# A change to a kernel

A Trainium2 kernel in raw Bass. Each change is traced through the code before it is run; then its result is given, and at the end why.

## The inputs

From the reference program:

~~~python
D_MODEL = 1024
BATCH = 1
SEQ = 512
DEPTH = 2
GRID_W = 64
CTX_LEN = 256
N_Q_HEADS = 8
N_KV_HEADS = 2
GQA_GROUP = N_Q_HEADS // N_KV_HEADS
HEAD_DIM = 128
ATTN_WIDTH = N_Q_HEADS * HEAD_DIM
KV_WIDTH = N_KV_HEADS * HEAD_DIM
ROPE_THETA = 10000.0
ROPE_FREQS = HEAD_DIM // 4
Q_BLOCK = 128
ATTN_SCALE = 1.0 / math.sqrt(HEAD_DIM)
GMLP_WIDTH = D_MODEL
GMLP_GROUPS = 4
GMLP_GROUP_DIM = GMLP_WIDTH // GMLP_GROUPS
CHUNK = 128
CONV_WIDTH = D_MODEL
CONV_KERNEL = 31
CONV_PAD = CONV_KERNEL // 2
N_BRANCHES = 3
D_FF = 4 * D_MODEL
EPS = 1e-6
Q_OFF = 0
K_OFF = Q_OFF + ATTN_WIDTH
V_OFF = K_OFF + KV_WIDTH
GU_OFF = V_OFF + KV_WIDTH
GV_OFF = GU_OFF + GMLP_WIDTH
CG_OFF = GV_OFF + GMLP_WIDTH
GATE_OFF = CG_OFF + 2 * CONV_WIDTH
IN_COLS = GATE_OFF + N_BRANCHES * D_MODEL
DEPTH_2 = 1
HEAD_DIM_2 = 64
GDN_HEADS = 6
GDN_CONV = 4
GDN_CHUNK = 64
GDN_WIDTH = GDN_HEADS * HEAD_DIM_2
NSA_HEADS = 6
NSA_KV_HEADS = 2
NSA_GROUP = NSA_HEADS // NSA_KV_HEADS
CMP_LEN = 32
WINDOW = 512
def setup_inputs(seed=0):
    out = dict(first_inputs(seed))
    for name, value in second_inputs(seed + 1).items():
        if name != "x":
            out[name + "_2"] = value
    return out
def setup_inputs(seed=0):
    import zlib
    import numpy as np
    out = dict(_drawn_inputs(seed))
    spreads = {}
    factors = {'ctx': 4.208,
     'q_norm_g': 8.0,
     'k_norm_g': 8.0,
     'conv_b': 7.147,
     'conv_norm_b': 8.0,
     'norm_mix_2': 5.479,
     'gdn_norm_2': 8.0,
     'nsa_q_norm_2': 8.0,
     'nsa_k_norm_2': 8.0,
     'cmp_pos_2': 6.276,
     'norm_ffn_2': 4.411}
    for name, (base, spread) in spreads.items():
        noise = np.random.default_rng([zlib.crc32(name.encode()), seed]).standard_normal(out[name].shape)
        drawn = base * np.exp(spread * noise) if base else spread * noise
        out[name] = __import__('jax').numpy.asarray(drawn.astype(out[name].dtype))
    for name, factor in factors.items():
        out[name] = (out[name] * factor).astype(out[name].dtype)
    return out
~~~

## The kernel

This version passes the check below. Parts that the changes do not touch are left out, as marked.

~~~python
from contextlib import ExitStack
import numpy as np
import concourse.bass as bass
from concourse import mybir
F32 = mybir.dt.float32
ALU = mybir.AluOpType
ACT = mybir.ActivationFunctionType
AX = mybir.AxisListType
P = 128
DM = 1024
KT = DM // P
TOK, CTX = 512, 256
NALL = TOK + CTX
MT, CT = TOK // P, CTX // P
AT = MT + CT
DEPTH = 2
HEADS, KVH, HD = 8, 2, 128
CONVK = 31
# ... lines 19 to 25 left out
    def __init__(self, sem, per_run, base=0):
        self.sem, self.per_run, self.base = sem, per_run, base
    def at(self, run, n):
        return self.sem, self.base + sum(self.per_run[:run]) + n
class Chain:
    def __init__(self, engine, sem):
        self.engine, self.sem, self.n, self.turn, self.per_turn = engine, sem, 0, 0, 0
    def link(self, instruction):
        instruction.then_inc(self.sem, 1)
        self.n += 1
        self.engine.wait_ge(self.sem, self.n + self.turn)
    def note(self, instruction):
        instruction.then_inc(self.sem, 1)
        self.n += 1
    def meet(self, back=0):
        self.engine.wait_ge(self.sem, self.n - back + self.turn)
    def enter(self, i, steps):
        self.turn, self.entry, self.steps = i * steps, self.n, steps
    def leave(self, turns):
        assert self.n - self.entry == self.steps, (self.n - self.entry, self.steps)
        self.turn, self.n = 0, self.entry + turns * self.steps
def build_program(nc, t, out):
    ctx = ExitStack()
    with ctx:
        def sbuf(name, shape, dt=F32):
            return ctx.enter_context(nc.sbuf_tensor("sb_" + name, shape, dt))
        def semaphore(name):
            return ctx.enter_context(nc.semaphore(name))
        def signal(name, *per_run, after=None):
            if after is not None:
                return Signal(after.sem, per_run, after.base + sum(after.per_run))
            return Signal(semaphore(name), per_run)
# ... lines 58 to 67 left out
        ident = sbuf("ident", [P, P])
# ... lines 69 to 74 left out
        cstate = sbuf("cstate", [P, 384])
# ... lines 76 to 82 left out
        psum = ctx.enter_context(nc.psum_tensor("psum", [P, 8 * 512], F32))
        mods = nc.dram_tensor("mods", (DEPTH, 2, 6 * DM), F32, kind="Internal").ap()
        def bank(b, n=512, at=0):
            return psum[:, b * 512 + at:b * 512 + at + n]
# ... lines 87 to 104 left out
        SN, SG, SY, SQ = 0, 6, 12, 24
# ... lines 106 to 176 left out
        BR = [KT] * (3 * DEPTH)
        s_bg_ps = signal("bg_ps", *BR)
        s_bg_sb = signal("bg_sb", *BR)
        s_bo_ps = signal("bo_ps", *BR)
        s_bo_sb = signal("bo_sb", *BR)
# ... lines 182 to 307 left out
        def mlp_act(fn, act, ch, run, add_pair=None, norm_pair=None):
# ... lines 309 to 338 left out
        def mlp_dve(dve, ch, run, into, early=None, before_last=None, add_pair=None, norm_pair=None):
# ... lines 340 to 343 left out
            def up_sums(e):
# ... lines 345 to 351 left out
                tt(s_[:, 2, :, :], a12, s_[:, 1, :, :], ALU.subtract).then_inc(s_w1_s.sem, 1)
            def token_sums():
# ... lines 354 to 356 left out
                tt(t_[:, 0, :, :], b12, b11, ALU.subtract).then_inc(s_ht_t.sem, 1)
                dve.wait_ge(*s_norm_hi.at(2 * run + 1, n))
                dve.wait_ge(*s_ht_t.at(run, 1))
                tt(t_[:, 1, :, :], b22, t_[:, 0, :, :], ALU.subtract).then_inc(s_ht_t.sem, 1)
                dve.wait_ge(*s_ht_t.at(run, 2))
                tt(t_[:, 2, :, :], t_[:, 1, :, :], b21, ALU.subtract).then_inc(s_ht_t.sem, 1)
                tt(b12, b22, b12, ALU.subtract).then_inc(s_ht_t.sem, 1)
            def down_sums(e):
# ... lines 365 to 371 left out
                tt(t_[:, 2, :, :], t_[:, 1, :, :], b21, ALU.subtract).then_inc(s_w2_t.sem, 1)
            def group_sums(e):
# ... lines 374 to 381 left out
                tt(s_[:, 2, :, :], a12, s_[:, 1, :, :], ALU.subtract).then_inc(s_hid_s.sem, 1)
# ... lines 383 to 461 left out
        def cols(w, c0, r0=0):
            v = w[r0:r0 + DM, :].rearrange("(t p) n -> p t n", p=P)
            return lambda i: v[:, :, bass.ds(c0 + i * COLS, COLS)]
        CH2 = 64
        NCH = TOK // CH2
        H2, D2, KV2 = 6, 64, 2
# ... lines 468 to 471 left out
        PJ_END = MT * PJW
# ... lines 473 to 477 left out
        hflat = ht[:, :, :].rearrange("p a b -> p (a b)")
# ... lines 479 to 484 left out
        conv_in = rc[:, PJ_END:PJ_END + 9 * XW].rearrange("p (c n) -> p c n", c=9)
        conv_out = ra[:, 0:9 * TOK].rearrange("p (c n) -> p c n", c=9)
        pj = rc[:, 0:PJ_END].rearrange("p (t n) -> p t n", t=MT)
# ... lines 488 to 495 stand in the diff
        lt, qkt = by_unit(rc[:, PJ_END:PJ_END + 3072]), by_unit(rc[:, PJ_END + 3072:PJ_END + 6144])
        lm = by_unit(kvflat)
        bt = by_unit(ktflat, 4)
        MASKS = ("prefix", "far", "near", "pair", "pair_t", "l2", "l4", "l8", "l16", "l32", "same", "first", "last")
        mask = {m: xtail[:, i * P:(i + 1) * P] for i, m in enumerate(MASKS)}
        levels = xtail[:, 5 * P:10 * P].rearrange("p (m n) -> p m n", m=5)
# ... lines 502 to 508 stand in the diff
        cmask = gflat[:, 128:256].rearrange("p (t n) -> p t n", t=MT)
        PAIRS = NSAH // 2
        hT = hflat[:, 0:9 * TOK].rearrange("p (g n) -> p g n", g=9)
        kcd = kvflat[:, 0:4 * TOK].rearrange("p (g n) -> p g n", g=4)
# ... lines 513 to 529 left out
        nsq = ring[:, 0, :, :].rearrange("p a b -> p (a b)")[:, 0:MT * 640].rearrange("p (t n) -> p t n", t=MT)
        nprobs = [rb[:, 1024 * i:1024 * (i + 1)].rearrange("p (e n) -> p e n", e=2) for i in range(3)]
        npt = [rb[:, 3072 + 1024 * i:4096 + 1024 * i].rearrange("p (e n) -> p e n", e=2) for i in range(2)]
# ... lines 533 to 538 stand in the diff
        s_cv_ps = signal("cv_ps", 9, after=s_att_s)
        s_cv_sb = signal("cv_sb", 9, after=s_att_e)
        s_pj_ps = signal("pj_ps", 16, after=s_att_t)
        s_pj_sb = signal("pj_sb", 16, after=s_att_pt)
        s_cv_done = signal("cv_done", 9, after=s_att_p)
        s_cv_act = signal("cv_act", 9, after=s_att_sb)
        s_tm_ps = signal("tm_ps", 9, after=s_att_o)
        s_tm_sb = signal("tm_sb", 9, after=s_bg_sb)
# ... lines 547 to 556 stand in the diff
        s_x_cm = signal("x_cm", 40)
        s_bt = signal("bt", 40)
        s_p1_ps = signal("p1_ps", 40)
        s_p1_sb = signal("p1_sb", 40)
# ... lines 561 to 571 stand in the diff
        s_s_up = signal("s_up", 9)
        s_par3 = signal("par3", 16 * 3)
        s_nt_ps = signal("nt_ps", 13)
# ... lines 575 to 609 left out
        def bc(ap, n):
            return ap.unsqueeze(2).to_broadcast([ap.shape[0], ap.shape[1], n])
        def rep(ap, r):
            return ap.unsqueeze(1).to_broadcast([ap.shape[0], r, ap.shape[1]])
        def by_head(ap):
            return ap.rearrange("p (h d) -> p h d", d=D2)
# ... lines 616 to 629 left out
        def second_pool(pool, ch, load):
# ... lines 631 to 652 left out
            pool.wait_ge(*s_nsa_rs.at(0, 1))
            for off, h, gain, at in NORMED:
                for i in range(MT):
# ... lines 656 to 662 stand in the diff
                for br, (off, h, gain, at) in enumerate(NORMED[1:]):
                    k_ = twice(by_head(pj[:, i, off:off + 2 * D2]))
                    g_ = rows2[:, gain:gain + D2].unsqueeze(1).unsqueeze(1).to_broadcast([P, 2, 2, D2])
                    last = pool.tensor_tensor(kdup[:, i, br, :].rearrange("p (h e d) -> p h e d", h=2, e=2), k_, g_,
# ... lines 667 to 669 left out
            pool.wait_ge(*s_s_up.at(0, NCH + 1))
# ... lines 671 to 674 left out
        def second_act(act, ch, fn, root, norm_root, norm_out):
# ... lines 676 to 689 left out
            for c in range(9):
                act.wait_ge(*s_tm_ps.at(0, c + 1))
                fn(qkv2[:, :, c * P:(c + 1) * P], bank(4 + c % 4).rearrange("p (t n) -> p t n", t=MT)).then_inc(s_tm_sb.sem, 1)
            act.wait_ge(*s_sm_dve.at(0, 1))
            fn(small[:, EY, :], small[:, AB, :], ACT.Exp, scale=-1.0).then_inc(s_sm_act.sem, 1)
            fn(rows2[:, R_AL:R_AL + 6], rows2[:, R_AL:R_AL + 6], ACT.Exp).then_inc(s_sm_act.sem, 1)
            fn(small[:, BETA, :].rearrange("p (t h) -> p t h", t=MT), pj[:, :, O_B:O_B + 6], ACT.Sigmoid).then_inc(s_sm_act.sem, 1)
            act.wait_ge(*s_sm_dve.at(0, 2))
            fn(small[:, LN_, :], small[:, UU, :], ACT.Ln).then_inc(s_sm_act.sem, 1)
            act.wait_ge(*s_sm_dve.at(0, 4))
            fn(small[:, EGC, :], small[:, GC, :], ACT.Exp)
            fn(small[:, EKD, :], small[:, KD, :], ACT.Exp)
            fn(glast[:, :, :], glast[:, :, :], ACT.Exp).then_inc(s_sm_act.sem, 1)
            act.wait_ge(*s_sm_dve.at(0, 5))
# ... lines 704 to 729 stand in the diff
                    act.wait_ge(*s_p1_ps.at(0, 8 * level + u + 1))
                    fn(lm[:, u, :, :], bank(u % 2, 384).rearrange("p (h n) -> p h n", h=3)).then_inc(s_p1_sb.sem, 1)
                def turned(u):
# ... lines 733 to 740 left out
                        turned(u - 1)
                if not last_level:
                    turned(7)
# ... lines 744 to 761 stand in the diff
                dst = kcd[:, g, :] if g < 4 else hT[:, g - 4, :]
                fn(dst, bank(g % 4), ACT.Copy, scale=D2 ** -0.5 if 4 <= g < 7 else 1.0).then_inc(s_nt_sb.sem, 1)
            fn(pj[:, :, O_GATE:O_GATE + 18], pj[:, :, O_GATE:O_GATE + 18], ACT.Sigmoid).then_inc(s_sm_act.sem, 1)
# ... lines 765 to 770 left out
            fn(ss[:, SQ:SQ + 24], ss[:, SQ:SQ + 24], ACT.Sqrt, scale=1.0 / D2, bias=eps[:, 0:1]).then_inc(s_sm_act.sem, 1)
            act.wait_ge(*s_sm_dve.at(0, 8))
            fn(ss[0:32, SY:SY + 2], ss[0:32, SY:SY + 2], ACT.Sqrt, scale=1.0 / D2, bias=eps[0:32, 0:1]).then_inc(s_sm_act.sem, 1)
            act.wait_ge(*s_cs_mx.at(0, 1))
            fn(csc, csc, ACT.Exp).then_inc(s_cs_e.sem, 1)
            act.wait_ge(*s_ct_ps.at(0, 1))
            fn(pcT[:, :, :], psum[0:32, 0:3072].rearrange("p (m n) -> p m n", m=24)).then_inc(s_ct_sb.sem, 1)
            def exps(u):
# ... lines 779 to 783 left out
                for e in range(2):
                    at = 2 * (u % 4) + e
                    last = fn(nprobs[u % 3][:, e, 0:n], bank(2 * (u % 2) + e, n), ACT.Exp,
                              bias=red[:, 2 * (u % 2) + e:2 * (u % 2) + e + 1], accum_out=ss[:, SQ + at:SQ + at + 1])
# ... lines 788 to 793 left out
            for u in range(NUNITS):
# ... lines 795 to 799 left out
                fn(npt[u % 2][:, :, 0:n], psum[:, 2048:3072].rearrange("p (e n) -> p e n", e=2)[:, :, 0:n]).then_inc(s_nt2_sb.sem, 1)
# ... lines 801 to 806 left out
            for k in range(2):
                act.wait_ge(*s_yc_ps.at(0, k + 1))
                fn(ycm[:, 6 + k, :], bank(4 + k), ACT.Copy, scale=vflat[:, 36 + k:37 + k]).then_inc(s_y_cm.sem, 1)
# ... lines 810 to 820 left out
        def second_pe(pe, take, turn, norm_turn, product, token_major):
# ... lines 822 to 828 left out
            for c in range(9):
# ... lines 830 to 834 left out
                if c == 1:
# ... lines 836 to 840 left out
                    turn(bank(6, 64), rb[0:64, 2432:2560]).then_inc(s_col2_ps.sem, 1)
# ... lines 842 to 844 left out
            for c in range(9):
# ... lines 846 to 850 left out
                for i in range(MT):
                    last = turn(bank(4 + c % 4, P, i * P), conv_out[:, c, i * P:(i + 1) * P])
# ... lines 853 to 855 left out
            for k, m in enumerate(("prefix", "same", "first", "last")):
                last = pe.matmul(bank(0, 24, 24 * k), mask[m], small[:, G, :], start=True, stop=True)
            last.then_inc(s_gs_ps.sem, 1)
# ... lines 859 to 887 stand in the diff
                for h in range(3):
                    last = turn(bank(u, P, h * P), lm[:, u, h, :])
                last.then_inc(s_lt_ps.sem, 1)
# ... lines 891 to 899 stand in the diff
                    pe.wait_ge(*s_x_cm.at(0, 8 * level + u + 1))
                    if u >= 2:
                        pe.wait_ge(*s_p1_sb.at(0, 8 * level + u - 1))
# ... lines 903 to 914 left out
                for u in range(8):
# ... lines 916 to 920 left out
                    for h in range(3):
                        last = pe.matmul(bank(2 + u % 3, P, h * P), lm[:, u, h, :], xit[:, u, h, :],
# ... lines 923 to 927 left out
                    turn_back(7)
            with pe.Fori(0, 4) as level:
                level_products(level, False)
# ... lines 931 to 969 stand in the diff
            pe.wait_ge(*s_cdup.at(0, 1))
            for g in range(13):
                if g == 4:
# ... lines 973 to 975 left out
                for i in range(MT):
                    last = turn(bank(g % 4, P, i * P), heads_slab(g, i))
# ... lines 978 to 1084 left out
            token_major(s_xw_ps, 0, s_x_mid_part, 4, MT, ycm, (),
                        after=lambda g: norm_turn(5, g - 6, xn_b) if g >= 6 else None)
# ... lines 1087 to 1089 left out
        def second_dve(dve, ch, norm_row, norm_out):
            tt, ts, stt = dve.tensor_tensor, dve.tensor_scalar, dve.scalar_tensor_tensor
            def sm(r):
                return small[:, r, :]
            def th(ap):
                return ap.rearrange("p (t h) -> p t h", t=MT)
            def copy(dst, src_):
                return dve.tensor_copy(dst, src_)
# ... lines 1098 to 1102 left out
            copy(vflat[:, 64:128], bank(6, 64)).then_inc(s_col2_sb.sem, 1)
# ... lines 1104 to 1116 left out
            stt(sm(AB), sm(XA), -1.0, sm(XA), op0=ALU.mult, op1=ALU.max).then_inc(s_sm_dve.sem, 1)
            dve.wait_ge(*s_sm_act.at(0, 1))
            ts(sm(UU), sm(EY), 1.0, None, ALU.add).then_inc(s_sm_dve.sem, 1)
            dve.wait_ge(*s_sm_act.at(0, 4))
            dve.wait_ge(*s_sm_dve.at(0, 2))
            ch.note(stt(sm(EY), sm(UU), 1.0, sm(EY), op0=ALU.subtract, op1=ALU.subtract))
            ch.link(dve.reciprocal(sm(KD), sm(UU)))
            ch.link(tt(sm(EY), sm(EY), sm(KD), ALU.mult))
            ch.link(tt(sm(LN_), sm(LN_), sm(EY), ALU.subtract))
            ch.link(stt(sm(LN_), sm(XA), 0.0, sm(LN_), op0=ALU.max, op1=ALU.add))
            ch.link(tt(th(sm(G)), th(sm(LN_)), rep(rows2[:, R_AL:R_AL + 6], MT), ALU.mult))
# ... lines 1128 to 1134 stand in the diff
            for i in range(MT):
                sq = ra[:, 768 * i:768 * (i + 1)]
                ch.link(tt(sq, qkv2[:, i, 0:768], qkv2[:, i, 0:768], ALU.mult))
                last = dve.tensor_reduce(ss[:, SQ + 12 * i:SQ + 12 * i + 12], by_head(sq), AX.X, ALU.add)
                ch.note(last) if i < MT - 1 else last.then_inc(s_sm_dve.sem, 1)
            dve.wait_ge(*s_sm_act.at(0, 6))
            ch.link(dve.reciprocal(rstd[:, SQ:SQ + 48], ss[:, SQ:SQ + 48]))
            for i in range(MT):
                q_ = rstd[:, SQ + 12 * i:SQ + 12 * i + 6]
                ch.link(ts(q_, q_, D2 ** -0.5, None, ALU.mult))
                last = tt(by_head(qkv2[:, i, 0:768]), by_head(qkv2[:, i, 0:768]),
                          bc(rstd[:, SQ + 12 * i:SQ + 12 * i + 12], D2), ALU.mult)
                ch.link(last) if i < MT - 1 else last.then_inc(s_qk2.sem, 1)
            dve.wait_ge(*s_qk2.at(0, 1))
            for i in range(MT):
                a = slice(6 * i, 6 * i + 6)
                ch.link(tt(by_head(kbe[:, i, :]), by_head(qkv2[:, i, 384:768]), bc(small[:, BETA, a], D2), ALU.mult))
                ch.link(tt(by_head(kbe[:, i, :]), by_head(kbe[:, i, :]), bc(small[:, EGC, a], D2), ALU.mult))
# ... lines 1153 to 1168 stand in the diff
            last.then_inc(s_qd2.sem, 1)
            dve.wait_ge(*s_nsa_sq.at(0, 1))
            dve.tensor_reduce(nss.rearrange("p (t h) -> p t h", t=MT), nsq.rearrange("p t (h d) -> p t h d", d=D2),
                              AX.X, ALU.add).then_inc(s_nsa_ss.sem, 1)
            dve.wait_ge(*s_lq.at(0, 8))
            for u in range(8):
                dve.wait_ge(*s_lt_sb.at(0, u + 1))
                ch.note(tt(xit[:, u, :, :], lt[:, u, :, :], rep(mask["pair_t"], 3), ALU.mult))
                ch.link(tt(xi[:, u, :, :], lm[:, u, :, :], rep(mask["pair"], 3), ALU.mult))
                ch.note(tt(xit[:, u, :, :], rep(ident[:, :], 3), xit[:, u, :, :], ALU.subtract))
                tt(xi[:, u, :, :], rep(ident[:, :], 3), xi[:, u, :, :], ALU.subtract).then_inc(s_x_cm.sem, 1)
            dve.wait_ge(*s_x_cm.at(0, 8))
            dve.wait_ge(*s_lt_sb.at(0, 8))
            with dve.Fori(0, 5) as level:
                def part(u):
                    if u >= 4:
                        dve.wait_ge(*s_p1_ps.at(0, 8 * level + u - 3))
                    tt(bt[:, u % 4, :, :], lt[:, u, :, :],
                           levels[:, level, :].unsqueeze(1).to_broadcast([P, 3, P]), ALU.mult).then_inc(s_bt.sem, 1)
                for u in range(4):
                    part(u)
                for u in range(8):
# ... lines 1191 to 1193 left out
                    tt(xit[:, u, :, :], xit[:, u, :, :], bank(2 + u % 3, 384).rearrange("p (h n) -> p h n", h=3),
                           ALU.subtract).then_inc(s_xx_sb.sem, 1)
            dve.wait_ge(*s_xx_sb.at(0, 40))
            dve.wait_ge(*s_p1_ps.at(0, 40))
            for i in range(MT):
                last = tt(by_head(kdec[:, i, :]), by_head(qkv2[:, i, 384:768]), bc(small[:, EKD, 6 * i:6 * i + 6], D2),
                          ALU.mult)
# ... lines 1201 to 1224 stand in the diff
                dve.wait_ge(*s_nt_sb.at(0, 2 + 2 * s))
                for par in range(2):
                    r = slice(D2 * par, D2 * par + D2)
# ... lines 1228 to 1235 left out
            for i in range(MT):
# ... lines 1237 to 1239 left out
                ch.note(last) if i < MT - 1 else last.then_inc(s_sm_dve.sem, 1)
            dve.wait_ge(*s_sm_act.at(0, 9))
            ch.link(dve.reciprocal(rstd[:, SQ:SQ + 24], ss[:, SQ:SQ + 24]))
            for i in range(MT):
# ... lines 1244 to 1247 left out
                ch.note(last) if i < MT - 1 else last.then_inc(s_sm_dve.sem, 1)
            dve.wait_ge(*s_hct_ps.at(0, 1))
            copy(hidT[:, :, :], bank(5, 256).rearrange("p (k n) -> p k n", k=2)).then_inc(s_hct_sb.sem, 1)
# ... lines 1251 to 1253 left out
            dve.tensor_reduce(ss[0:32, SY:SY + 2], by_head(ctmp), AX.X, ALU.add).then_inc(s_sm_dve.sem, 1)
# ... lines 1255 to 1262 left out
            copy(ckT[:, :, :], bank(7, 96).rearrange("p (g n) -> p g n", g=3)).then_inc(s_ckt_sb.sem, 1)
# ... lines 1264 to 1271 left out
            tt(sc, sc, bc(rstd[:, SQ + 24:SQ + 48], KEYS), ALU.subtract).then_inc(s_cs_mx.sem, 1)
# ... lines 1273 to 1282 left out
            tt(sc, sc, bc(rstd[:, SQ:SQ + 24], KEYS), ALU.mult).then_inc(s_cs_p.sem, 1)
            def peak(u):
                i, g, br = nsa[u]
                two = pair_banks(u)
# ... lines 1287 to 1291 left out
                ts(red[:, 2 * (u % 2):2 * (u % 2) + 2], r_, -1.0, None, ALU.mult).then_inc(s_ns_mx.sem, 1)
# ... lines 1293 to 1331 left out
        def _(sp):
            loaded = [0]
            def fetch(src, freed, width=COLS, sixteen=False, four=False):
# ... lines 1335 to 1338 left out
                dst = ring[:, slot, :, 0:width]
                if sixteen:
                    dst = ring[:, slot, :, :].rearrange("p a b -> p (a b)").rearrange("p (t n) -> p t n", t=16)
                if four:
                    dst = down_block(slot)
                sp.dma_start(dst, src).then_inc(wl[slot], 16)
# ... lines 1345 to 1406 left out
        def _(pool):
            ch = Chain(pool, chain_sem["pool"])
            def load(dst, src, name):
                pool.dma_start(dst, src).then_inc(name.sem, 16)
# ... lines 1411 to 1416 left out
            def late_load(k):
                l, block = late_source(k)
                w, _, _, bias = late_at(k)
# ... lines 1420 to 1436 left out
            for l in range(DEPTH):
# ... lines 1438 to 1463 left out
                for b in range(3):
                    run = 3 * l + b
                    for j in range(KT):
                        pool.wait_ge(*s_bo_sb.at(run, j + 1))
# ... lines 1468 to 1500 left out
        def _(act):
            ch = Chain(act, chain_sem["act"])
            def fn(out_, in_, f=ACT.Copy, **kw):
                return act.activation(out_, in_, f, **kw)
            def root(at, n, width, name):
                fn(ss[:, at:at + n], ss[:, at:at + n], ACT.Sqrt, scale=1.0 / width, bias=eps[:, 0:1]).then_inc(name.sem, 1)
# ... lines 1507 to 1509 left out
            def norm_out(run, part, k):
# ... lines 1511 to 1513 left out
                for j in range(4):
                    last = fn(ht[:, j, i * P:(i + 1) * P], bank(2 * (k % 2), P, j * P), ACT.Identity,
                              scale=fused[:, part, j, v:v + 1], bias=modc[:, 2 * part, j, v:v + 1])
# ... lines 1517 to 1521 left out
            def drain(name, l, out_name, out_of, base, f, after=None):
# ... lines 1523 to 1529 left out
            def attention(l):
                us = units(l)
                def exps(u):
# ... lines 1533 to 1536 left out
                    fn(probs[u % 3][:, 0:nk * P], bank(2 * (u % 2), nk * P), ACT.Exp,
                           scale=HD ** -0.5, bias=red[:, u % 2:u % 2 + 1],
                           accum_out=red[:, 2 + u % 2:3 + u % 2]).then_inc(s_att_e.sem, 1)
                heads = [u for u in range(len(us)) if us[u][4]]
                def head(o):
                    h, col = us[heads[o]][0:2]
# ... lines 1543 to 1567 left out
            def conv_silu(l):
                for j in range(KT):
                    act.wait_ge(*s_normed.at(l, j + 1))
                    for v, (a, m) in enumerate(streams(l)):
                        last = fn(u_cm[:, j, a:a + m], conv_slot(j, v * (TOK + 2 * PAD), m), ACT.Silu,
                                  scale=vec[:, j, CONVK + 3:CONVK + 4], bias=vec[:, j, CONVK + 4:CONVK + 5])
                    last.then_inc(s_conv_cm.sem, 1)
            def gates_out(l, b, j):
                run = 3 * l + b
                act.wait_ge(*s_bg_ps.at(run, j + 1))
# ... lines 1578 to 1591 left out
            for l in range(DEPTH):
# ... lines 1593 to 1627 left out
                for h in range(HEADS + KVH):
                    act.wait_ge(*s_qk_ps.at(l, h + 1))
                    dst = q_cm[:, h, :] if h < HEADS else kt[:, h - HEADS, :]
# ... lines 1631 to 1637 left out
                drain(s_cgb_ps, l, s_cgb_sb, lambda j, v, a, m: conv_slot(j + 1, PAD + v * (TOK + 2 * PAD), m),
                      4, ACT.Sigmoid)
                for b in range(3):
                    run = 3 * l + b
                    for c in range(2):
# ... lines 1643 to 1655 left out
                        for j in range(4 * c, 4 * c + 4):
# ... lines 1657 to 1663 left out
                            last.then_inc(s_bo_sb.sem, 1)
# ... lines 1665 to 1690 left out
        def _(pe):
# ... lines 1692 to 1697 left out
            def turn(out_, in_):
                k = in_.shape[0]
                return pe.transpose(out_, in_, ident[0:k, 0:k])
# ... lines 1701 to 1766 left out
            def attention(l):
                us = units(l)
                heads = [u for u in range(len(us)) if us[u][4]]
                def scores(u):
                    h, col, _, tiles, _ = us[u]
# ... lines 1772 to 1783 left out
                def head(u):
                    h, col, _, tiles, _ = us[u]
# ... lines 1786 to 1814 left out
            for l in range(DEPTH):
# ... lines 1816 to 1845 left out
                for b in range(2):
                    token_major(s_qkv_ps, l, s_qkv_sb, b * n, n, ht, [s_cols_ready.at(l, 1)] if b == 0 else (),
                                after=qkv_late)
# ... lines 1849 to 1852 left out
                channel_major(s_gu_ps, l, s_gu_sb, 2, 0, ht, l, [s_vec_sb.at(0, 1)] if l else (),
                              after=(lambda j: late(LATE0 + j)) if l == 0 else None)
# ... lines 1855 to 1886 left out
                for b, rhs in enumerate((u_cm, q_cm, u_cm)):
# ... lines 1888 to 1896 left out
                    for c in range(2):
                        if b == 2 and c:
                            pass
                        elif b == 2:
                            channel_major(s_bg_ps, run, s_bg_sb, 1, 4, ht, l, [s_bg_sb.at(run - 1, KT), s_mean_sb.at(l, 1)])
                            slot = take()
                            for j in range(4, KT):
# ... lines 1904 to 1906 left out
                                product(4 + 2 * (j % 2), slot, j % 4, ht, streams(l)).then_inc(s_bg_ps.sem, 1)
# ... lines 1908 to 1932 left out
                pe.wait_ge(*s_bo_sb.at(3 * l + 2, KT))
                token_major(s_y_ps, l, s_y_sb, n, n, acc, (),
                            after=lambda g: norm_turn(2 * l + 1, g - n - 2, y_tm) if g >= n + 2 else None)
# ... lines 1936 to 1940 left out
        def _(dve):
            ch = Chain(dve, chain_sem["dve"])
            tt, ts, stt = dve.tensor_tensor, dve.tensor_scalar, dve.scalar_tensor_tensor
            def reciprocal(at, n):
                ch.link(dve.reciprocal(rstd[:, at:at + n], ss[:, at:at + n]))
            def norm_row(run, i, k, rows):
                dve.wait_ge(*s_norm_rms.at(run, k + 1))
                reciprocal(SN + i, 1)
                ts(rows[:, i, :], x[:, i, :], rstd[:, SN + i:SN + i + 1], None, ALU.mult).then_inc(s_norm_xn.sem, 1)
# ... lines 1950 to 1970 left out
            def softmax(l):
                us = units(l)
                def peak(u):
# ... lines 1974 to 1976 left out
                    ts(red[:, u % 2:u % 2 + 1], red[:, 6 + u % 2:7 + u % 2], -(HD ** -0.5), None, ALU.mult).then_inc(s_att_mx.sem, 1)
                peak(0)
                peak(1)
                for u in range(len(us)):
# ... lines 1981 to 1984 left out
                    ts(pr, pr, red[:, 4 + u % 2:5 + u % 2], None, ALU.mult).then_inc(s_att_p.sem, 1)
                    if u + 2 < len(us):
                        peak(u + 2)
            def normalise_heads(l):
# ... lines 1989 to 1993 left out
                for u, (b, i) in enumerate(tiles):
                    heads = 4 if b < 2 else KVH
# ... lines 1996 to 2008 left out
                    def halves(ap):
# ... lines 2010 to 2019 left out
            def convolve(l):
                n = TOK if NT[l] == MT else GW - 2 * PAD
                halves = ((0, n // 2), (n // 2, n - n // 2))
# ... lines 2023 to 2066 left out
            def late_row(k):
                _, _, row, bias = late_at(k)
# ... lines 2069 to 2075 left out
            for l in range(DEPTH):
# ... lines 2077 to 2098 left out
                for b in range(3):
                    for i in range(n if b < 2 else AT):
                        dve.wait_ge(*s_qkv_sb.at(l, g + 1))
                        heads = 4 if b < 2 else KVH
# ... lines 2103 to 2151 left out
                def add_pair(q):
                    two = [rc[:, (1 + k) * DM:(2 + k) * DM] for k in range(2)]
# ... lines 2154 to 2188 left out
    same = i // 64 == j // 64
# ... lines 2190 to 2225 left out
~~~

## The check

Each version is built for the chip and then run in the instruction-level simulator with its race detector on. The run must end, and the outputs must be finite and agree with the reference within bounds. A version can fail by a data race, a semaphore race, a deadlock, NaN or inf, wrong values, a read of memory that it has not written, or a refusal by the build. The simulator fills memory that was never written with NaN and refuses most reads of bytes that still belong to an earlier tile.

## Change 1, to the kernel above

~~~diff
--- before.py
+++ after.py
@@ -488,8 +488,11 @@
         qkv2 = rb[:, 0:MT * QKV].rearrange("p (t n) -> p t n", t=MT)
         kbe = rb[:, MT * QKV:MT * QKV + 1536].rearrange("p (t n) -> p t n", t=MT)
         kdec = ktflat.rearrange("p (t n) -> p t n", t=MT)
-        qT = hflat[0:D2, 0:3072].rearrange("p (h n) -> p h n", h=H2)
-        kT = hflat[0:D2, 3072:6144].rearrange("p (h n) -> p h n", h=H2)
+        HP = H2 // 2
+        qT = hflat[:, 0:HP * TOK].rearrange("p (g n) -> p g n", g=HP)
+        kT = hflat[:, HP * TOK:2 * HP * TOK].rearrange("p (g n) -> p g n", g=HP)
+        def one_head(ap, h, i):
+            return ap[D2 * (h % 2):D2 * (h % 2) + D2, h // 2, i * P:(i + 1) * P]
         def by_unit(ap, n=8):
             return ap.rearrange("p (u h n) -> p u h n", u=n, h=3)
         xi, xit = by_unit(ra[:, 0:3072]), by_unit(ra[:, 3072:6144])
@@ -502,7 +505,7 @@
         NSM = 12
         small = xtail[:, 13 * P:13 * P + NSM * 24].rearrange("p (r n) -> p r n", r=NSM)
         XA, AB, EY, UU, G, GC, NGC, KD, EGC, EKD, LN_, BETA = range(NSM)
-        state = cstate[0:D2, :]
+        state = cstate[:, :].rearrange("p (g d) -> p g d", g=HP)
         glast = sbuf("glast", [P, 2, 24])
         R_AL, R_DT, R_GN, R_QN, R_KN, R_CM = 0, 6, 16, 80, 144, 336
         cneg = gflat[:, 0:128].rearrange("p (t n) -> p t n", t=MT)
@@ -533,6 +536,13 @@
         bands = rc[:, PJ_END:PJ_END + 1536].rearrange("p (m n) -> p m n", m=12)
         mT = ra[0:D2, 0:2048].rearrange("p (g n) -> p g n", g=4)
         NUNITS = 24
+        def by_parity(u, at):
+            two = psum[:, 1024 + 1024 * (u % 3):2048 + 1024 * (u % 3)]
+            return [two[:, 512 * (h % 2) + 256 * (h // 2) + at:512 * (h % 2) + 256 * (h // 2) + at + P] for h in range(3)]
+        def key_products(u):
+            return by_parity(u, 0)
+        def query_products(u):
+            return by_parity(u, P)
         s_par2 = signal("par2", 16 * 13)
         s_col2_ps = signal("col2_ps", 1)
         s_col2_sb = signal("col2_sb", 1)
@@ -547,10 +557,11 @@
         s_sm_dve = signal("sm_dve", 16)
         s_sm_act = signal("sm_act", 16)
         s_gs_ps = signal("gs_ps", 1)
-        s_h2_ps = signal("h2_ps", 18, after=s_bg_ps)
-        s_h2_sb = signal("h2_sb", 18, after=s_bo_sb)
+        s_h2_ps = signal("h2_ps", 9, after=s_bg_ps)
+        s_h2_sb = signal("h2_sb", 9, after=s_bo_sb)
         s_dec_ps = signal("dec_ps", 8, after=s_bo_ps)
         s_dec_sb = signal("dec_sb", 8)
+        s_dec_m = signal("dec_m", 8)
         s_lq = signal("lq", 8, after=s_att_mx)
         s_lt_ps = signal("lt_ps", 8, after=s_sv_ps)
         s_lt_sb = signal("lt_sb", 8)
@@ -561,11 +572,13 @@
         s_xx_ps = signal("xx_ps", 40)
         s_xx_sb = signal("xx_sb", 40)
         s_xt_ps = signal("xt_ps", 32)
-        s_wu_ps = signal("wu_ps", 8)
-        s_w_sb = signal("w_sb", 8)
-        s_u_sb = signal("u_sb", 8)
+        s_wu_ps = signal("wu_ps", MT)
+        s_w_sb = signal("w_sb", MT)
+        s_u_sb = signal("u_sb", MT)
         s_vs_ps = signal("vs_ps", 8)
         s_vn = signal("vn", 8)
+        s_qs_ps = signal("qs_ps", 8)
+        s_kv_ps = signal("kv_ps", 8)
         s_o2_ps = signal("o2_ps", 8)
         s_o2_sb = signal("o2_sb", 8)
         s_oi_sb = signal("oi_sb", 8)
@@ -656,7 +669,7 @@
                     p_ = by_head(pj[:, i, off:off + h * D2])
                     last = pool.tensor_tensor(p_, p_, bc(nrs[:, 10 * i + at:10 * i + at + h], D2), ALU.mult)
             ch.link(last)
-            pool.wait_ge(*s_wu_ps.at(0, 8))
+            pool.wait_ge(*s_wu_ps.at(0, MT))
             for i in range(MT):
                 q_ = by_head(pj[:, i, O_Q:O_Q + 384])
                 pool.tensor_tensor(q_, q_, rep(rows2[:, R_QN:R_QN + D2], 6), ALU.mult)
@@ -704,26 +717,19 @@
             fn(ss[:, SQ:SQ + 48], ss[:, SQ:SQ + 48], ACT.Sqrt, bias=eps[:, 0:1]).then_inc(s_sm_act.sem, 1)
             def heads_out(g):
                 act.wait_ge(*s_h2_ps.at(0, g + 1))
-                dst = (qT, kT, qT)[g // 6][:, g % 6, :]
-                fn(dst, bank(g % 4)[0:D2, :]).then_inc(s_h2_sb.sem, 1)
-            for g in range(12):
+                fn((qT, kT, qT)[g // HP][:, g % HP, :], bank(g % 4)).then_inc(s_h2_sb.sem, 1)
+            for g in range(2 * HP):
                 heads_out(g)
             for u in range(8):
-                i, h0 = u // 2, 3 * (u % 2)
-                act.wait_ge(*s_dec_ps.at(0, u + 1))
-                for h in range(3):
-                    at = 6 * i + h0 + h
-                    fn(lm[:, u, h, :], bank(4 * (u % 2), P, h * P), ACT.Exp, scale=-1.0,
-                       bias=small[:, GC, at:at + 1])
-                    last = fn(qkt[:, u, h, :], bank(4 * (u % 2) + 1, P, h * P), ACT.Exp,
-                              bias=small[:, NGC, at:at + 1])
-                last.then_inc(s_dec_sb.sem, 1)
+                act.wait_ge(*s_dec_m.at(0, u + 1))
+                fn(lm[:, u, :, :], lm[:, u, :, :], ACT.Exp, scale=-1.0)
+                fn(qkt[:, u, :, :], qkt[:, u, :, :], ACT.Exp).then_inc(s_dec_sb.sem, 1)
             for u in range(8):
                 act.wait_ge(*s_lt_ps.at(0, u + 1))
                 fn(lt[:, u, :, :], bank(u, 384).rearrange("p (h n) -> p h n", h=3)).then_inc(s_lt_sb.sem, 1)
             act.wait_ge(*s_nsa_ss.at(0, 1))
             fn(nss, nss, ACT.Sqrt, scale=1.0 / D2, bias=eps[:, 0:1]).then_inc(s_nsa_rt.sem, 1)
-            for g in range(12, 18):
+            for g in range(2 * HP, 3 * HP):
                 heads_out(g)
             def level_evictions(level, last_level):
                 def first(u):
@@ -744,18 +750,17 @@
             with act.Fori(0, 4) as level:
                 level_evictions(level, False)
             level_evictions(4, True)
-            for u in range(8):
-                i, h0 = u // 2, 3 * (u % 2)
-                act.wait_ge(*s_wu_ps.at(0, u + 1))
-                fn(kT[:, h0:h0 + 3, i * P:(i + 1) * P],
-                       bank(2 * (u % 2), 384)[0:D2, :].rearrange("p (h n) -> p h n", h=3)).then_inc(s_w_sb.sem, 1)
+            for i in range(MT):
+                act.wait_ge(*s_wu_ps.at(0, i + 1))
+                fn(kT[:, :, i * P:(i + 1) * P],
+                   bank(2 * (i % 2), 384).rearrange("p (g n) -> p g n", g=HP)).then_inc(s_w_sb.sem, 1)
             for i in range(MT):
                 last = fn(cdup[:, i, :].rearrange("p (h e d) -> p h e d", h=4, e=2),
                           twice(by_head(pj[:, i, O_KV:O_KV + 4 * D2])))
             last.then_inc(s_cdup.sem, 1)
             for c in range(NCH):
                 i, r = c // 2, slice(CH2 * (c % 2), CH2 * (c % 2) + CH2)
-                act.wait_ge(*s_o2_ps.at(0, c + 1))
+                act.wait_ge(*s_qs_ps.at(0, c + 1))
                 fn(qkv2[r, i, 0:384], bank(1 + c % 2, 384)[r, :]).then_inc(s_o2_sb.sem, 1)
             for g in range(13):
                 act.wait_ge(*s_nt_ps.at(0, g + 1))
@@ -859,29 +864,28 @@
             def heads_cm(g):
                 if g >= 4:
                     pe.wait_ge(*s_h2_sb.at(0, g - 3))
-                at = (0, 384, 0)[g // 6] + (g % 6) * D2
+                at = (0, 384, 0)[g // HP] + (g % HP) * P
                 for i in range(MT):
-                    last = turn(bank(g % 4, P, i * P)[0:D2, :], qkv2[:, i, at:at + D2])
+                    last = turn(bank(g % 4, P, i * P), qkv2[:, i, at:at + P])
                 last.then_inc(s_h2_ps.sem, 1)
             pe.wait_ge(*s_qk2.at(0, 1))
-            for g in range(12):
+            for g in range(2 * HP):
                 heads_cm(g)
-            pe.wait_ge(*s_h2_sb.at(0, 12))
+            pe.wait_ge(*s_h2_sb.at(0, 2 * HP))
             pe.wait_ge(*s_tm_sb.at(0, 9))
             for u in range(8):
-                i, h0, b0 = u // 2, 3 * (u % 2), 4 * (u % 2)
+                i, h0 = u // 2, 3 * (u % 2)
                 if u >= 2:
-                    pe.wait_ge(*s_lq.at(0, u - 1))
+                    pe.wait_ge(*s_dec_m.at(0, u - 1))
+                if u >= 3:
+                    pe.wait_ge(*s_lq.at(0, u - 2))
                 for h in range(3):
                     at = 6 * i + h0 + h
-                    gb = small[:, G, at:at + 1].to_broadcast([P, P])
-                    for b, m in ((0, "far"), (1, "near")):
-                        pe.matmul(bank(b0 + b, P, h * P), gb, mask["prefix"], start=True, stop=False)
-                        pe.matmul(bank(b0 + b, P, h * P), ident[:, :], mask[m], start=False, stop=True)
-                    k_ = kT[:, h0 + h, i * P:(i + 1) * P]
-                    pe.matmul(bank(b0 + 2, P, h * P), k_, k_, start=True, stop=True)
-                    last = pe.matmul(bank(b0 + 3, P, h * P), k_, qT[:, h0 + h, i * P:(i + 1) * P],
-                                     start=True, stop=True)
+                    pe.matmul(bank(u % 2, P, h * P), small[:, G, at:at + 1].to_broadcast([P, P]), mask["prefix"],
+                              start=True, stop=True)
+                    k_ = one_head(kT, h0 + h, i)
+                    pe.matmul(key_products(u)[h], k_, k_, start=True, stop=True)
+                    last = pe.matmul(query_products(u)[h], k_, one_head(qT, h0 + h, i), start=True, stop=True)
                 last.then_inc(s_dec_ps.sem, 1)
             pe.wait_ge(*s_lq.at(0, 8))
             for u in range(8):
@@ -891,9 +895,9 @@
             pe.wait_ge(*s_qd2.at(0, 1))
             pe.wait_ge(*s_x_cm.at(0, 8))
             pe.wait_ge(*s_lt_sb.at(0, 8))
-            for g in range(12, 18):
+            for g in range(2 * HP, 3 * HP):
                 heads_cm(g)
-            pe.wait_ge(*s_h2_sb.at(0, 18))
+            pe.wait_ge(*s_h2_sb.at(0, 3 * HP))
             def level_products(level, last_level):
                 def first(u):
                     pe.wait_ge(*s_bt.at(0, 8 * level + u + 1))
@@ -931,39 +935,40 @@
             level_products(4, True)
             pe.wait_ge(*s_xx_sb.at(0, 40))
             pe.wait_ge(*s_vb2.at(0, 1))
-            for u in range(8):
-                i, h0 = u // 2, 3 * (u % 2)
-                if u >= 2:
-                    pe.wait_ge(*s_w_sb.at(0, u - 1))
-                    pe.wait_ge(*s_u_sb.at(0, u - 1))
-                for h in range(3):
-                    at = (h0 + h) * D2
-                    pe.matmul(bank(2 * (u % 2), P, h * P)[0:D2, :], kbe[:, i, at:at + D2], xit[:, u, h, :],
-                              start=True, stop=True)
-                    last = pe.matmul(bank(2 * (u % 2) + 1, D2, h * D2), xit[:, u, h, :],
+            for i in range(MT):
+                if i >= 2:
+                    pe.wait_ge(*s_w_sb.at(0, i - 1))
+                    pe.wait_ge(*s_u_sb.at(0, i - 1))
+                for h in range(H2):
+                    at, u = h * D2, 2 * i + h // 3
+                    pe.matmul(bank(2 * (i % 2), P, h // 2 * P)[D2 * (h % 2):D2 * (h % 2) + D2, :],
+                              kbe[:, i, at:at + D2], xit[:, u, h % 3, :], start=True, stop=True)
+                    last = pe.matmul(bank(2 * (i % 2) + 1, D2, at), xit[:, u, h % 3, :],
                                      qkv2[:, i, 768 + at:768 + at + D2], start=True, stop=True)
                 last.then_inc(s_wu_ps.sem, 1)
-            pe.wait_ge(*s_w_sb.at(0, 8))
-            pe.wait_ge(*s_u_sb.at(0, 8))
+            pe.wait_ge(*s_w_sb.at(0, MT))
+            pe.wait_ge(*s_u_sb.at(0, MT))
             for c in range(NCH):
                 i, r0 = c // 2, CH2 * (c % 2)
                 r, col = slice(r0, r0 + CH2), slice(c * CH2, (c + 1) * CH2)
                 pe.wait_ge(*s_s_up.at(0, c + 1))
-                for h in range(H2):
-                    last = pe.matmul(bank(0, D2, h * D2)[r, :], kT[:, h, col], state[:, h * D2:(h + 1) * D2],
-                                     start=True, stop=True)
+                for g in range(HP):
+                    last = pe.matmul(bank(0, P, g * P)[r, :], kT[:, g, col], state[:, g, :], start=True, stop=True)
                 last.then_inc(s_vs_ps.sem, 1)
-                pe.wait_ge(*s_vn.at(0, c + 1))
                 if c >= 2:
                     pe.wait_ge(*s_oi_sb.at(0, c - 1))
+                for g in range(HP):
+                    last = pe.matmul(bank(1 + c % 2, P, g * P)[r, :], qT[:, g, col], state[:, g, :],
+                                     start=True, stop=True)
+                last.then_inc(s_qs_ps.sem, 1)
+                pe.wait_ge(*s_vn.at(0, c + 1))
+                for g in range(HP):
+                    last = pe.matmul(bank(3, P, g * P), kdec[r, i, g * P:(g + 1) * P],
+                                     qkv2[r, i, 768 + g * P:768 + (g + 1) * P], start=True, stop=True)
+                last.then_inc(s_kv_ps.sem, 1)
                 for h in range(H2):
-                    vn = qkv2[r, i, 768 + h * D2:768 + (h + 1) * D2]
-                    pe.matmul(bank(3, D2, h * D2)[0:D2, :], kdec[r, i, h * D2:(h + 1) * D2], vn,
-                              start=True, stop=True)
-                    pe.matmul(bank(1 + c % 2, D2, h * D2)[r, :], qT[:, h, col], state[:, h * D2:(h + 1) * D2],
-                              start=True, stop=True)
-                    last = pe.matmul(bank(4 + c % 2, D2, h * D2)[r, :], qkt[r, 2 * i + h // 3, h % 3, r0:r0 + CH2], vn,
-                                     start=True, stop=True)
+                    last = pe.matmul(bank(4 + c % 2, D2, h * D2)[r, :], qkt[r, 2 * i + h // 3, h % 3, r0:r0 + CH2],
+                                     qkv2[r, i, 768 + h * D2:768 + (h + 1) * D2], start=True, stop=True)
                 last.then_inc(s_o2_ps.sem, 1)
             pe.wait_ge(*s_oi_sb.at(0, NCH))
             pe.wait_ge(*s_s_up.at(0, NCH + 1))
@@ -1128,7 +1133,6 @@
             ts(sm(G), sm(G), -1.0, None, ALU.mult).then_inc(s_sm_dve.sem, 1)
             dve.wait_ge(*s_gs_ps.at(0, 1))
             ch.note(copy(sm(GC), bank(0, 24)))
-            ch.note(ts(sm(NGC), bank(0, 24), -1.0, None, ALU.mult))
             ch.link(copy(glast[:, :, :], bank(0, 48, 48).rearrange("p (a n) -> p a n", a=2)))
             tt(sm(KD), bank(0, 24, 24), sm(GC), ALU.subtract).then_inc(s_sm_dve.sem, 1)
             dve.wait_ge(*s_tm_sb.at(0, 9))
@@ -1153,16 +1157,30 @@
                 last = tt(by_head(qkv2[:, i, 768:1152]), by_head(qkv2[:, i, 768:1152]), bc(small[:, BETA, a], D2),
                           ALU.mult)
                 ch.note(last) if i < MT - 1 else last.then_inc(s_vb2.sem, 1)
+            def exponents(u):
+                i, h0 = u // 2, 3 * (u % 2)
+                dve.wait_ge(*s_dec_ps.at(0, u + 1))
+                for h in range(3):
+                    at = 6 * i + h0 + h
+                    for dst, m in ((lm, "far"), (qkt, "near")):
+                        last = stt(dst[:, u, h, :], bank(u % 2, P, h * P), small[:, GC, at:at + 1], mask[m],
+                                   op0=ALU.subtract, op1=ALU.add)
+                last.then_inc(s_dec_m.sem, 1)
+            exponents(0)
+            exponents(1)
             for u in range(8):
                 i, h0 = u // 2, 3 * (u % 2)
                 dve.wait_ge(*s_dec_sb.at(0, u + 1))
                 for h in range(3):
                     at = 6 * i + h0 + h
-                    ch.note(stt(lm[:, u, h, :], bank(4 * (u % 2) + 2, P, h * P), small[:, BETA, at:at + 1],
+                    ch.note(stt(lm[:, u, h, :], key_products(u)[h], small[:, BETA, at:at + 1],
                                 lm[:, u, h, :], op0=ALU.mult, op1=ALU.mult))
-                three = bank(4 * (u % 2) + 3, 384).rearrange("p (h n) -> p h n", h=3)
-                tt(qkt[:, u, :, :], three, qkt[:, u, :, :], ALU.mult).then_inc(s_lq.sem, 1)
-            dve.wait_ge(*s_h2_ps.at(0, 12))
+                for h in range(3):
+                    last = tt(qkt[:, u, h, :], query_products(u)[h], qkt[:, u, h, :], ALU.mult)
+                last.then_inc(s_lq.sem, 1)
+                if u + 2 < 8:
+                    exponents(u + 2)
+            dve.wait_ge(*s_h2_ps.at(0, 2 * HP))
             for i in range(MT):
                 q_ = by_head(qkv2[:, i, 0:384])
                 last = tt(q_, q_, bc(small[:, EGC, 6 * i:6 * i + 6], D2), ALU.mult)
@@ -1201,24 +1219,30 @@
             ch.link(last)
             dve.wait_ge(*s_nsa_rt.at(0, 1))
             dve.reciprocal(nrs, nss).then_inc(s_nsa_rs.sem, 1)
-            for u in range(8):
-                i, h0 = u // 2, 3 * (u % 2)
-                dve.wait_ge(*s_wu_ps.at(0, u + 1))
-                copy(qkv2[:, i, 768 + h0 * D2:768 + (h0 + 3) * D2], bank(2 * (u % 2) + 1, 192)).then_inc(s_u_sb.sem, 1)
-            dve.wait_ge(*s_u_sb.at(0, 8))
-            dve.memset(state[:, :], 0.0).then_inc(s_s_up.sem, 1)
+            for i in range(MT):
+                dve.wait_ge(*s_wu_ps.at(0, i + 1))
+                copy(qkv2[:, i, 768:1152], bank(2 * (i % 2) + 1, 384)).then_inc(s_u_sb.sem, 1)
+            dve.wait_ge(*s_u_sb.at(0, MT))
+            dve.memset(cstate[:, :], 0.0).then_inc(s_s_up.sem, 1)
             for c in range(NCH):
                 i, r0 = c // 2, CH2 * (c % 2)
                 r = slice(r0, r0 + CH2)
                 dve.wait_ge(*s_vs_ps.at(0, c + 1))
                 v_ = qkv2[r, i, 768:1152]
                 tt(v_, v_, bank(0, 384)[r, :], ALU.subtract).then_inc(s_vn.sem, 1)
+                dve.wait_ge(*s_qs_ps.at(0, c + 1))
+                dve.wait_ge(*s_s_up.at(0, c + 1))
+                halves = [(slice(D2 * e, D2 * e + D2), slice(6 * i + e, 6 * i + 6, 2)) for e in range(2)]
+                for q, heads in halves:
+                    ch.note(tt(state[q, :, q], state[q, :, q], bc(glast[q, c % 2, heads], D2), ALU.mult))
+                dve.wait_ge(*s_kv_ps.at(0, c + 1))
+                ch.meet()
+                for q, heads in halves:
+                    last = tt(state[q, :, q], state[q, :, q], bank(3, 384).rearrange("p (g d) -> p g d", g=HP)[q, :, q],
+                              ALU.add)
+                last.then_inc(s_s_up.sem, 1)
+                dve.wait_ge(*s_o2_sb.at(0, c + 1))
                 dve.wait_ge(*s_o2_ps.at(0, c + 1))
-                dve.wait_ge(*s_s_up.at(0, c + 1))
-                ch.link(tt(by_head(state[:, :]), by_head(state[:, :]),
-                           bc(glast[0:D2, c % 2, 6 * i:6 * i + 6], D2), ALU.mult))
-                tt(state[:, :], state[:, :], bank(3, 384)[0:D2, :], ALU.add).then_inc(s_s_up.sem, 1)
-                dve.wait_ge(*s_o2_sb.at(0, c + 1))
                 tt(qkv2[r, i, 0:384], qkv2[r, i, 0:384], bank(4 + c % 2, 384)[r, :], ALU.add).then_inc(s_oi_sb.sem, 1)
             ch.link(dve.memset(ra[:, 0:2048].rearrange("p (r n) -> p r n", n=KEYS)[:, :, KEYS - 1:KEYS], 0.0))
             for s in range(2):
~~~

### Trace

1. Hunks in order.
- qT and kT become head pairs on 128 partitions: hflat columns 0:1536 and 1536:3072. `one_head` picks 64 partitions.
- `state` becomes [128, 3, 128] over cstate.
- `by_parity` places products in banks 2 to 7.
- h2 counts go 18 to 9; wu, w and u counts go 8 to MT=4; dec_m, qs_ps and kv_ps are new.
- Pool waits on wu_ps MT.
- ACT: full-bank evictions, in-place Exp, W eviction per tile, and the copy in the scan now waits on qs_ps.
- PE: paired transposes, one prefix matmul per head without mask matmuls, wu per tile, scan matmuls on pairs.
- DVE: the NGC write is gone, `exponents` is new, u copies are per tile, the state update is on diagonal blocks.

2. Paired transposes. `turn(bank(g % 4, P, i * P), qkv2[:, i, at:at + P])` has g=0 at columns 0, g=3 at 384, g=5 at 640, and g=6 back at 0. Each output is [128,128], so head 2g lands on partitions 0-63 and head 2g+1 on 64-127. `one_head` uses `h % 2` and `h // 2`, which agrees. Bank reuse: g=4 waits h2_sb 1 and g=5 waits 2. PE waits h2_sb 6 before the decay loop. For g=6,7,8 the banks are 2,3,0. Transposes of lm into bank(u) came between, and `pe.wait_ge(*s_lt_sb.at(0, 8))` covers them. qT is rewritten by ACT after h2_ps 7, which PE signals after its last read of qT. PE increments 9 and ACT's last wait is 9.

3. Decay algebra. Old lm was exp(-(prefix+far)+GC); new is exp(-(prefix-GC+far)), the same. Old qkt was exp(prefix+near-GC); new is the same sum. `stt` takes one PSUM tensor, a [P,1] scalar and one SBUF tensor, which is legal. NGC is read by no printed line any more; its only printed reader was the removed `bias=small[:, NGC, ...]`. GC is complete before its DVE readers, since the following `ch.link(copy(glast...` waits the whole chain count, the noted copy included. The dropped note lowers both count and wait, because Chain counts itself.

4. Does DVE see the far and near masks loaded? The load lines are left out. PE reads "prefix" of the same xtail before dec_ps, and DVE waits dec_ps. Whether one DMA carries all masks is not printed.

5. Decay banks. u=0: prefix in bank 0, products in 2,3. u=1: bank 1, products 4,5. u=2: bank 0, products 6,7, waits dec_m 1. u=3: bank 1, products 2,3, waits dec_m 2 and lq 1. u=7: bank 1, products 4,5, waits dec_m 6 and lq 5 (unit 4 is done, which used 4,5). So each reader finishes before the overwrite. The Trainium skill's PSUM page warns that two row tiles may not write one bank at once. Here h=0 and h=2 share a bank and a head parity, and h=1 has the other bank. For u=0, bank 2 holds heads 0,2 (row tile 0); for u=3 it holds heads 3,5 (row tile 64), with lq 1 in between. Columns are 0, 256 for keys and 128, 384 for queries, all within 512.

6. Deadlock in this loop? DVE does exponents(0), (1), needing dec_ps 1 and 2, which need nothing from DVE here. Its u=0 then waits dec_sb 1, which ACT gives after dec_m 1. exponents(2) needs dec_ps 3, and PE u=2 needs only dec_m 1. exponents(7), run in u=5 after lq 6, needs PE u=7, which needs dec_m 6 and lq 5. No cycle.

7. lm and qkt have a new first writer, DVE instead of ACT. Could an older reader of kvflat or of the rc region still be running? DVE waits dec_ps 1; PE got there through tm_sb 9 and h2_sb 6, so ACT's earlier work and PE's own are behind it. The in-place Exp pair signals on its second instruction; the skill's tensor page calls the ACT queue strict FIFO, and the printed EGC, EKD, glast trio signals in that manner.

8. W and U. For tile i, h=0..5 writes partitions 64*(h%2), columns 128*(h//2) of bank 2*(i%2), so all [128,384] is written before the eviction. These are different column tiles with one full row tile, which the PSUM page permits in one bank. U goes to bank 2*(i%2)+1, columns 0:384. `u = 2 * i + h // 3` with `h % 3` names the right xit. i=2 waits w_sb 1 and u_sb 1; i=3 waits 2. v of tile i is overwritten only after wu_ps i+1, when its reads are done. Pool's new MT is the full count.

9. Scan, values. `dve.memset(cstate[:, :], 0.0)` zeroes all 384 columns on 128 partitions; only `state[q, :, q]` is ever written again, so off-diagonal blocks remain zero. kT·state then gives heads 2g and 2g+1 side by side, matching v's column order. kv computes cross blocks too, but only `[q, :, q]` is read. For i=3, e=1, the slice is 19:24:2, giving 19, 21, 23: heads 1, 3, 5. Shape [64,3,64] agrees on every operand, and both SBUF inputs start at the same partition.

10. glast is now read on partitions 64-127. It is copied and exponentiated on all 128, so it is written. Its value there depends on columns 64-127 of "first" and "last", whose definitions are left out. A mask by row alone would give equal values; this cannot be closed from the print.

11. Scan, order. c=0: vs reads state after s_up 1; qs follows with no wait; DVE signals vn 1, waits qs_ps 1 and s_up 1, then multiplies. PE completes matmuls in order, so vs and qs reads of the state are over. kv goes after vn 1 into bank 3; DVE adds after kv_ps 1 and `ch.meet()`, then s_up 2. c=1: bank 0 is rewritten after s_up 2, past DVE's read; bank 3 likewise. c=2: bank 1 and bank 4 return, behind `s_oi_sb.at(0, c - 1)` = 1, itself behind o2_sb 1. c=7: banks 2 and 5, oi_sb 6, and s_up reaches 9, its declared count. No wait points forward around a loop: o2_ps c+1 precedes vs of c+1 on PE.

12. ACT's copy moved earlier, to qs_ps. It overwrites q columns of qkv2, last read by PE in heads_cm(8) long before; DVE's v_ write uses columns 768 up. The later hT writes wait nt_ps, which PE gives after oi_sb 8.

13. New bytes: hflat partitions 64-127 and cstate partitions 64-127. Another tenant there would be in unseen lines; none printed. Three more semaphores; the total cannot be formed.

14. Weighing: no printed line yields a fault. The riskiest access is the diagonal state update against the pair matmuls, closed by `dve.wait_ge(*s_qs_ps.at(0, c + 1))` and the whole-cstate memset. Remaining doubt sits in the unseen mask definitions and in possible tenants of the upper partitions. The forecast is a pass.

Verdict before the run: it passes the check (chance of passing: 85 in 100).

### Result

The version passed the check.

## Why change 1 passed

A near version failed with a data race:

~~~text
PsumBankConflict: PSUM bank conflict (core 0): PE WRITE(psum) and the earlier PE WRITE(psum) both use PSUM bank 2, partitions 0-31, and nothing orders them: the earlier instruction is PE instruction #5410 and engine PE is only synchronized with PE instructions through #5408. PSUM collision: two Tensor Engine matmuls from different row tiles (stationary operands at SBUF partitions 0 and 64, tiling mode 64x128) write the same PSUM bank quadrant (partitions 0-127 and 0-127) without ordering. The PE array runs different row tiles of one tiling mode concurrently; on trn2 this is NRT error 1004 (PSUM_COLLISION) at 4 or more fp32 columns per matmul and silently wrong sums at 1-2 columns.
[cut]
~~~

From that version to this one:

~~~diff
--- before.py
+++ after.py
@@ -537,4 +537,11 @@
         mT = ra[0:D2, 0:2048].rearrange("p (g n) -> p g n", g=4)
         NUNITS = 24
+        def by_parity(u, at):
+            two = psum[:, 1024 + 1024 * (u % 3):2048 + 1024 * (u % 3)]
+            return [two[:, 512 * (h % 2) + 256 * (h // 2) + at:512 * (h % 2) + 256 * (h // 2) + at + P] for h in range(3)]
+        def key_products(u):
+            return by_parity(u, 0)
+        def query_products(u):
+            return by_parity(u, P)
         s_par2 = signal("par2", 16 * 13)
         s_col2_ps = signal("col2_ps", 1)
@@ -878,6 +885,6 @@
                               start=True, stop=True)
                     k_ = one_head(kT, h0 + h, i)
-                    pe.matmul(bank(2 + 2 * (u % 3), P, h * P), k_, k_, start=True, stop=True)
-                    last = pe.matmul(bank(3 + 2 * (u % 3), P, h * P), k_, one_head(qT, h0 + h, i), start=True, stop=True)
+                    pe.matmul(key_products(u)[h], k_, k_, start=True, stop=True)
+                    last = pe.matmul(query_products(u)[h], k_, one_head(qT, h0 + h, i), start=True, stop=True)
                 last.then_inc(s_dec_ps.sem, 1)
             pe.wait_ge(*s_lq.at(0, 8))
@@ -1167,8 +1174,9 @@
                 for h in range(3):
                     at = 6 * i + h0 + h
-                    ch.note(stt(lm[:, u, h, :], bank(2 + 2 * (u % 3), P, h * P), small[:, BETA, at:at + 1],
+                    ch.note(stt(lm[:, u, h, :], key_products(u)[h], small[:, BETA, at:at + 1],
                                 lm[:, u, h, :], op0=ALU.mult, op1=ALU.mult))
-                three = bank(3 + 2 * (u % 3), 384).rearrange("p (h n) -> p h n", h=3)
-                tt(qkt[:, u, :, :], three, qkt[:, u, :, :], ALU.mult).then_inc(s_lq.sem, 1)
+                for h in range(3):
+                    last = tt(qkt[:, u, h, :], query_products(u)[h], qkt[:, u, h, :], ALU.mult)
+                last.then_inc(s_lq.sem, 1)
                 if u + 2 < 8:
                     exponents(u + 2)
~~~

The easiest place to break is the decay loop. Pairing the heads makes `one_head` start a stationary operand at partition 0 or 64, so neighbouring heads are matmuls on different row tiles. `by_parity` keeps them apart through `512 * (h % 2)`. For u=0, heads 0 and 2 go to bank 2 and head 1 to bank 3. For u=3, heads 3 and 5 (start 64) go to bank 2 and head 4 to bank 3. Bank 2 changes row tile only across units, behind `pe.wait_ge(*s_lq.at(0, u - 2))`.

The near version wrote all three key products of a unit to `bank(2 + 2 * (u % 3), P, h * P)`. Its message names bank 2 and stationary operands at partitions 0 and 64. The pair is likely the key products of two neighbouring heads of one unit that uses bank 2. Disjoint columns did not help.

The rule is in the message and on the PSUM page of the Trainium skill: different row tiles must not write one bank × quadrant at the same time. The kernel before the change held every head at partitions 0 to 63, in `hflat[0:D2, ...]`, so these products had one row tile.

The trace in hindsight. The forecast was right. Step 5 decided it: it cites the row-tile rule, and its banks and waits recount correctly (u=7: banks 4 and 5, `dec_m` 6, `lq` 5).

Step 13 is false in "none printed": `hT = hflat[:, 0:9 * TOK]` is a printed tenant of partitions 64-127. Step 12 had already ordered its writes, through `nt_ps` after `oi_sb` 8.

Step 14 names the diagonal state update as riskiest; the near run points to the decay banks of step 5.

Steps 4 and 10 rested on left-out mask lines, and step 13 on unseen tenants. The pass settles these doubts for the simulator: masks loaded in time, glast right on the upper partitions, no clash there. Nothing was run on a chip.

To carry over. When a change packs two 64-row heads into one 128-partition tile, list the row tile and PSUM bank of every matmul that reads a half. Check that matmuls from different row tiles of one tiling mode either use different banks or quadrants or have a wait or an explicit drain between them, even where their columns are disjoint.
